# A change to a kernel

A Trainium2 kernel in raw Bass. Each change is traced through the code before it is run; then its result is given, and at the end why.

## The inputs

From the reference program:

~~~python
D_MODEL = 1024
BATCH = 1
SEQ = 512
DEPTH = 2
N_GROUPS = 4
GROUP_WIDTH = D_MODEL // N_GROUPS
D_MIX = N_GROUPS * GROUP_WIDTH
HEAD_DIM = 64
N_HEADS_G = GROUP_WIDTH // HEAD_DIM
RWKV_LORA = 32
RWKV_DECAY_SCALE = math.exp(-0.5)
RWKV_LNX_EPS = 64e-5
RWKV_IN = 3 * GROUP_WIDTH + 2 * RWKV_LORA
RWKV_COLS = RWKV_IN + GROUP_WIDTH
BRANCH_COLS = 4 * GROUP_WIDTH
W_IN_COLS = RWKV_COLS + 3 * BRANCH_COLS
CONV_WIDTH = 3
MOBA_BLOCK = 256
MOBA_TOPK = 3
MOBA_QBLOCK = 128
RET_CHUNK = 128
REL_BUCKETS = 32
REL_MAX_DIST = 128
NORM_EPS = 1e-6
kernel_name = "hymba_style_rwkv7_conv_moba_retnet_hybrid"
_drawn_inputs = setup_inputs
def setup_inputs(seed: int = 0) -> dict:
    key = jax.random.key(seed)
    ks = jax.random.split(key, 17)
    f32 = jnp.float32
    nrm = lambda k, shape: jax.random.normal(k, shape, f32)
    G, L = GROUP_WIDTH, RWKV_LORA
    return {
        "x": nrm(ks[0], (BATCH, SEQ, D_MODEL)),
        "norm_w": 1.0 + 0.02 * nrm(ks[1], (DEPTH, D_MODEL)),
        "w_in": nrm(ks[2], (DEPTH, D_MODEL, W_IN_COLS)) * D_MODEL ** -0.5,
        "w_out": nrm(ks[3], (DEPTH, D_MIX, D_MODEL)) * D_MIX ** -0.5,
        "rwkv_mu": jax.random.uniform(ks[4], (DEPTH, RWKV_IN), f32),
        "rwkv_w0": 0.5 * nrm(ks[5], (DEPTH, G)),
        "rwkv_w2": nrm(ks[6], (DEPTH, L, G)) * 0.5 * L ** -0.5,
        "rwkv_a0": 0.5 * nrm(ks[7], (DEPTH, G)),
        "rwkv_a2": nrm(ks[8], (DEPTH, L, G)) * 0.5 * L ** -0.5,
        "rwkv_k_k": 0.85 + 0.05 * nrm(ks[9], (DEPTH, G)),
        "rwkv_k_a": 1.0 + 0.05 * nrm(ks[10], (DEPTH, G)),
        "rwkv_r_k": 0.1 * nrm(ks[11], (DEPTH, N_HEADS_G, HEAD_DIM)),
        "rwkv_lnx_w": 1.0 + 0.02 * nrm(ks[12], (DEPTH, G)),
        "rwkv_lnx_b": 0.02 * nrm(ks[13], (DEPTH, G)),
        "conv_w": nrm(ks[14], (DEPTH, CONV_WIDTH, G)) * CONV_WIDTH ** -0.5,
        "rel_bias": 0.5 * nrm(ks[15], (REL_BUCKETS, N_HEADS_G)),
        "final_norm_w": 1.0 + 0.02 * nrm(ks[16], (D_MODEL,)),
    }
def setup_inputs(seed=0):
    import zlib
    import numpy as np
    out = dict(_drawn_inputs(seed))
    spreads = {}
    factors = {'rwkv_k_k': 8.0,
     'rwkv_lnx_w': 6.953,
     'rwkv_lnx_b': 6.882,
     'final_norm_w': 8.165,
     'rel_bias': 3.522}
    for name, (base, spread) in spreads.items():
        noise = np.random.default_rng([zlib.crc32(name.encode()), seed]).standard_normal(out[name].shape)
        drawn = base * np.exp(spread * noise) if base else spread * noise
        out[name] = __import__('jax').numpy.asarray(drawn.astype(out[name].dtype))
    for name, factor in factors.items():
        out[name] = (out[name] * factor).astype(out[name].dtype)
    return out
~~~

## The kernel

This version passes the check below. Parts that the changes do not touch are left out, as marked.

~~~python
import math
from contextlib import ExitStack
import numpy as np
import concourse.bass as bass
from concourse import mybir
F32 = mybir.dt.float32
F32R = mybir.dt.float32r
I32 = mybir.dt.int32
U8 = mybir.dt.uint8
ALU = mybir.AluOpType
ACT = mybir.ActivationFunctionType
AX_X = mybir.AxisListType.X
P = 128
DEPTH = 2
T = 512
D = 1024
G = 256
HEADS = 4
N = 64
NT = T // P
KT = D // P
CH = 64
NCH = T // CH
MATS = NT * HEADS
# ... lines 25 to 27 left out
NORM_EPS = 1e-6
# ... lines 29 to 31 left out
LEVELS = [16, 32]
RAW, HI, LO = 2, 4, 4
DIST = T + P
PITCH = CH * CH + CH
RWKV, CONV, MOBA, RET = 0, 1088, 2112, 3136
TILE_COLS = {"wa": 768, "rwkv_g0": 832, "rwkv_g1": 960}
for _base, _names in ((RWKV, ("r", "k", "v")), (CONV, ("cb", "cc", "ch", "conv_g")),
                      (MOBA, ("mq", "mk", "mv", "moba_g")), (RET, ("rq", "rk", "rv", "ret_g"))):
    for _i, _n in enumerate(_names):
# ... lines 41 to 54 stand in the diff
    return sum(high_on_pool(j) == on_pool for j in range(i))
MU, W0, A0, KKP, KAP, RKP, LNW, LNB, CONVW = 0, 7, 9, 11, 13, 15, 17, 19, 21
# ... lines 57 to 68 left out
PARTS = ((0, 1), (2,), (3,))
# ... lines 70 to 76 left out
    out, at = [], 0
# ... lines 78 to 83 left out
def layer_steps():
    s = [("k_pair",)]
    s += [("shift", "k0"), ("shift", "k1"), ("kk_input",), ("shift", "wa"), ("shift", "r0"), ("kk_square",),
          ("kk_norm",), ("kk_unit", 0), ("lora_tanh",), ("shift", "r1"), ("kk_unit", 1), ("lora",), ("shift", "v0"), ("decay_scan",), ("shift", "v1"),
# ... lines 88 to 97 stand in the diff
    after[0] += [("retain_state",), ("retain_scores", 0)]
    after[1] += [("centre_v",), ("inverse_eye",)]
    after[2] += [("retain_values", 0), ("retain_out", 0), ("retain_scores", 1)]
    after[4] += [("retain_values", 1), ("retain_out", 1)]
# ... lines 102 to 108 stand in the diff
        mid[12 + c].insert(0, ("chain", c))
    after[9] += [("ret_root",), ("ret_recip", 0)]
# ... lines 111 to 119 left out
    for i, step in [(10, ("ret_recip", 1)), (11, ("ret_recip", 2)), (12, ("ret_recip", 3)), (13, ("ret_finish", 0)), (14, ("ret_finish", 1)),
                    (21, ("conv_taps", 0)), (24, ("conv_taps", 1)), (22, ("ln_recip", 0)), (23, ("ln_recip", 1)), (25, ("ln_recip", 2)), (26, ("ln_recip", 3)),
                    (26, ("ln_scale", 0)), (27, ("ln_scale", 1)), (28, ("rwkv_finish", 0))]:
        after[i].append(step)
    for i in range(slots):
        step, job = last[i // 2], project_name(last[i // 2])
# ... lines 126 to 132 left out
def project_name(step):
    kind = step[0]
    if kind == "gate":
        return f"{step[1]}_g{step[2]}"
    if kind in ("conv_c", "conv_h", "conv_b"):
# ... lines 138 to 142 left out
def bank_jobs():
    turns = [(f"h{t}{a}", 4 + (2 * t + a) % 4, 1) for t in range(NT) for a in range(2)]
# ... lines 145 to 153 stand in the diff
    def any6(name, readers=1, banks=(2, 3, 4, 5, 6, 7)):
        layer.append((name, banks[turn[0] % len(banks)], readers))
        turn[0] += 1
    for step in STEPS:
        kind = step[0]
# ... lines 159 to 170 left out
        elif kind == "lora":
            for n in ("zw0", "za0", "zw1", "za1"):
                any6(n)
        elif kind == "bonus":
# ... lines 175 to 188 stand in the diff
            layer += [(f"y{step[1]}_0", 5, 1), (f"y{step[1]}_1", 6, 1)]
        elif kind == "inverse_yt":
# ... lines 191 to 226 left out
def trunk_kernel(nc, x, norm_w, w_in, w_out, rwkv_mu, rwkv_w0, rwkv_w2, rwkv_a0, rwkv_a2, rwkv_k_k,
# ... lines 228 to 232 left out
    for part, names in (("pro", pro), ("layer", per_layer)):
# ... lines 234 to 236 left out
        for name, bank, readers in names:
# ... lines 238 to 242 left out
        part = "pro" if layer < 0 else "layer"
        bank, nf, nr, readers = place[part, name]
# ... lines 245 to 248 left out
    with ExitStack() as ctx:
        def sb(name, shape, dt=F32):
            return ctx.enter_context(nc.sbuf_tensor(name, shape, dt))
        bank = [ctx.enter_context(nc.psum_tensor(f"bank{i}", [P, 512], F32)) for i in range(8)]
        XY = sb("x_or_y", [P, KT, T])
        act_hi = sb("act_hi", [P, KT, T], F32R)
        act_lo = sb("act_lo", [P, KT, T], F32R)
        w_raw = sb("w_raw", [P, RAW, KT, P])
        w_hi = sb("w_hi", [P, HI, KT, P], F32R)
        w_lo = sb("w_lo", [P, LO, KT, P], F32R)
        PG = 1040
# ... lines 260 to 273 left out
        def page(i, n=1):
            return pages[:, i * PG:(i + n - 1) * PG + 1024]
        def pair(i):
            return page(i).rearrange("p (a t) -> p a t", a=2)
# ... lines 278 to 284 left out
        R, K, V, TH, TA, KN, PI = (pair(i) for i in (0, 1, 2, 3, 4, 5, 7))
        Pd = pages[:, 6 * PG:7 * PG].rearrange("p (a c t) -> p a c t", a=2, c=NCH)
        AR = pages[:, 8 * PG:8 * PG + 2048].rearrange("p (x a t) -> p x a t", x=2, a=2)
# ... lines 288 to 294 stand in the diff
        SC = pages[:, 16 * PG:16 * PG + MATS * 256].rearrange("p (m c) -> p m c", m=MATS)
        MQ, MK = pair(4), pair(7)
        Ti, TiT = (page(i).rearrange("p (s j c) -> p s j c", s=2, j=2 * HEADS) for i in (3, 5))
        Xe = {n: XY[:, k:k + 2].rearrange("p s (j c) -> p s j c", c=CH) for n, k in zip(LEVELS, (4, 2))}
        RQ, RK = pair(21), pair(22)
# ... lines 300 to 304 left out
        first_pair = pages[:, 0:2 * D].rearrange("p (k r c) -> p k r c", k=KT, r=2)
        par_rows = page(24)[0:N_ROWS, 0:DEPTH * P].rearrange("r (l c) -> r l c", l=DEPTH)
# ... lines 307 to 313 stand in the diff
        first_sq, sq_base = small[:, 28:32], small[:, 32:36]
# ... lines 315 to 322 left out
        LNS, RY, RSQ = pair(11), pair(8), pair(24)
        sem = {}
        def s(name):
            if name not in sem:
                sem[name] = ctx.enter_context(nc.semaphore(name))
            return sem[name]
        bank_full = [s(f"bank{i}_full") for i in range(8)]
        bank_read = [s(f"bank{i}_read") for i in range(8)]
        SIGNALS = {
# ... lines 332 to 334 left out
            "decay_exp": 4, "beta": 1, "kappa": 1, "alpha": 3, "rho": 3, "rkv": 2, "pads": 1, "blocks_done": 1, "blocks_turned": 1, "ret_prefix": 1, "conv_tap": 2, "ln_scaled": 2, "ln_affine": 2,
# ... lines 336 to 342 stand in the diff
        def full(job, layer):
            b, nf, _, _ = locate(job, layer)
            return bank_full[b], nf + 1
        def read(job, layer, n=None):
            b, _, nr, readers = locate(job, layer)
            return bank_read[b], nr + (readers if n is None else n)
        def ps(job, layer):
            return bank[locate(job, layer)[0]]
        def done(job, layer):
            return bank_read[locate(job, layer)[0]]
# ... lines 353 to 364 stand in the diff
            return s(f"w_loaded{i % RAW}"), 16 * (i // RAW)
# ... lines 366 to 369 left out
        def _(sp):
            def load(dst, src, name):
                sp.dma_start(dst, src).then_inc(s(name), 16)
            a1 = COL["ident"][1]
            load(norm_row, norm_w[0:1, :], "norm_loaded")
            n_stream = len(STREAM)
            def load_weights(i):
                layer, j = divmod(i, n_stream)
                if i >= 2 + RAW:
                    sp.wait_ge(s("w_split"), i - RAW + 1)
                n = 2 * LORA if STREAM[j] == "wa" else P
                if j < len(TILES):
                    c = TILE_COLS[TILES[j]]
                    dst, src = w_raw[:, i % RAW, :, 0:n], w_in[layer, :, c:c + n]
                else:
                    a, pair = divmod(j - len(TILES), 4)
                    k = Y_ORDER[2 * pair]
                    dst = w_raw[:, i % RAW].rearrange("p k c -> p (k c)").rearrange("p (j c) -> p j c", j=2)
                    src = w_out[layer, k * P:(k + 2) * P, a * T:(a + 1) * T]
                sp.dma_start(dst, src.rearrange("(k p) c -> p k c", p=P)).then_inc(s(f"w_loaded{i % RAW}"), 16)
            def load_first_pair(a):
                k, c = slice(a * KT // 2, (a + 1) * KT // 2), TILE_COLS["k0"]
                dst = first_pair[:, k].rearrange("p k r c -> p k (r c)")
# ... lines 393 to 426 left out
            def blocks_out(layer):
                sp.wait_ge(*read("scores311", layer))
                for c in range(2):
                    load(chunk_rows(a_scratch, c, 0, MATS), SC[head_rows(c), :, 128:192], "a_out")
                sp.wait_ge(s("a_out"), 32 * (layer + 1))
                load(A_blk, blocks_of(a_scratch), "blocks_in")
# ... lines 433 to 454 left out
            for layer in range(DEPTH):
                while i < (layer + 1) * n_stream:
                    j = i - layer * n_stream
                    if j == len(TILES) + 4:
                        sp.wait_ge(*full("moba_y1", layer))
                        weight = norm_w[layer + 1] if layer < DEPTH - 1 else final_norm_w
                        load(norm_next, weight.partition_broadcast(P), "next_loaded")
                        for n, t in enumerate(ROW_ORDER):
                            sp.wait_ge(*at("y_split", layer, 2 * n + 2))
                            if layer > 0:
                                sp.wait_ge(s("x_spill"), 16 * NT * layer)
# ... lines 466 to 468 left out
                    if i == 12:
# ... lines 470 to 484 stand in the diff
                    for k in range(3):
                        load_weights(i)
                        i += 1
                    for t in range(NT):
                        sp.wait_ge(*read(f"o1_{t}", layer))
                        load(x_scratch[t], x_rows[:, t, :], "x_spill")
            for t in range(NT):
                for a in range(2):
                    sp.wait_ge(*at(f"h_rows{a}", DEPTH, t + 1))
                    sp.dma_start(out[0, t * P:(t + 1) * P, a * T:(a + 1) * T], h_rows(t, a)).then_inc(s("stored"), 16)
            sp.wait_ge(s("stored"), 16 * 2 * NT)
        @block.gpsimd
        def _(pool):
# ... lines 498 to 502 left out
            H = KT // 2
# ... lines 504 to 517 stand in the diff
                        pool.wait_ge(*raw_in(i, a))
                        pool.tensor_tensor(w_hi[:, i % HI, k, 0:n], raw, one.unsqueeze(2).to_broadcast([P, H, n]), ALU.mult).then_inc(s("w_high_pool"), 1)
                        pool.wait_ge(s("w_high_pool"), 2 * highs_before(i, True) + a + (i == 0))
                    else:
                        pool.wait_ge(s("w_high"), 2 * highs_before(i, False) + a + 1)
                    low = w_hi[:, i % HI, k, n:2 * n] if lora else w_lo[:, i % LO, k, :]
# ... lines 524 to 529 stand in the diff
            mm = pe.matmul
            def begin(job, layer):
                b, nf, nr, _ = locate(job, layer)
                if nr > 0:
                    pe.wait_ge(bank_read[b], nr)
                return bank[b]
            def end(ins, job, layer):
                ins.then_inc(bank_full[locate(job, layer)[0]], 1)
# ... lines 538 to 559 left out
            for layer in range(DEPTH):
                in_quarters = set()
# ... lines 562 to 569 stand in the diff
                    mm(b[:, :], hi, act_hi[:, k, :], start=n == 0, stop=False)
# ... lines 571 to 576 stand in the diff
                        end(ins, job, layer)
                def quarter(job, q):
# ... lines 579 to 612 left out
                def k_pair():
# ... lines 614 to 625 left out
                    k_part("k1", 0, range(4, 8))
                    if layer == 0:
# ... lines 628 to 633 stand in the diff
                def copy(job):
                    project(job)
                def gate(group, p):
                    project(f"{group}_g{p}")
                def conv_c(p):
                    project(f"cc{p}")
                def conv_h(p):
# ... lines 641 to 654 left out
                def lora():
# ... lines 656 to 660 left out
                def bonus():
                    for p in range(2):
# ... lines 663 to 673 stand in the diff
                        else:
                            pe.wait_ge(*at({"kap": "kappa", "bet": "beta", "alp": "alpha"}[what], layer))
                        b = begin(f"rows_{what}{p}", layer)
                        for t in range(NT):
                            ins = pe.transpose(b[:, t * P:(t + 1) * P], src[:, p, t * P:(t + 1) * P], ident)
                        end(ins, f"rows_{what}{p}", layer)
                def scores(t):
# ... lines 681 to 717 left out
                def inverse_yt(n):
# ... lines 719 to 723 left out
                    for j, odd, c in IMAGE:
# ... lines 725 to 727 left out
                        ins = mm(banks[c][o, j * CH:(j + 1) * CH], Xe[n][r, c, j, :], TiT[r, c, j, :], start=True, stop=True)
                        if j == 2 * HEADS - 1 and odd:
# ... lines 730 to 737 stand in the diff
                        last = qb == PARTS[u % len(PARTS)][-1]
                        for hh in range(2):
# ... lines 740 to 743 left out
                def attend_turn(u):
                    first, n = unit_first(u), len(unit_blocks(u))
                    for hh in range(2):
# ... lines 747 to 750 left out
                                ins = pe.transpose(b[:, c:c + P], PB[:, hh, c:c + P], ident)
                        end(ins, f"pt{u}_{hh}", layer)
# ... lines 753 to 760 stand in the diff
                    for qb, c0, w in unit_blocks(u):
# ... lines 762 to 791 left out
                def chunk_gh():
# ... lines 793 to 840 left out
                def chunk_y():
# ... lines 842 to 844 left out
                    for p in range(2):
                        for t in range(NT):
                            for hh in range(2):
                                for c in range(2):
                                    n, r, o = 2 * t + c, head_rows(hh), head_rows(hh ^ c)
                                    if n > 0:
                                        ins = mm(ps(f"y{c}", layer)[o, (p * NT + t) * CH:(p * NT + t + 1) * CH], ST[r, p, n, :],
                                                 AR[r, 1, p, chunk_place(n) * CH:(chunk_place(n) + 1) * CH], start=False, stop=True, skip_group_check=True)
# ... lines 853 to 860 stand in the diff
                        hs = slice(h * N, (h + 1) * N)
# ... lines 862 to 865 left out
                def retain_scores(p):
# ... lines 867 to 899 left out
                def out_rows(q, ts):
                    i = layer * len(STREAM) + len(TILES) + q
                    a, pair = divmod(q, 4)
                    hi, lo = (w[:, i % n].rearrange("p k c -> p (k c)") for w, n in ((w_hi, HI), (w_lo, LO)))
                    pe.wait_ge(s("w_split"), i + 1)
                    for j in range(2):
# ... lines 906 to 909 left out
                        for t in ts:
                            tc = slice(t * P, (t + 1) * P)
                            first, last = pair == 0 and j == 0, pair == 3 and j == 1
# ... lines 913 to 923 left out
                def out_end():
# ... lines 925 to 931 left out
                    if layer < DEPTH - 1:
                        turn(1, layer + 1)
# ... lines 934 to 940 stand in the diff
                           chain=chain, chunk_y=chunk_y, retain_state=retain_state, retain_scores=retain_scores, retain_values=retain_values,
# ... lines 942 to 946 left out
        def _(act):
# ... lines 948 to 955 left out
            for two in (0, 2):
                for t in (two, two + 1):
                    act.wait_ge(s(f"x_loaded{t}"), 16)
                    go(page(12), page(17 + t), ACT.Square, scale=D ** -0.5, accum_out=mean_sq[:, t:t + 1]).then_inc(s("x_mean"), 1)
# ... lines 960 to 963 left out
                if two == 0:
                    act.wait_ge(*raw_in(1, 0))
                    go(w_hi[:, 1, 0:KT // 2, :], raw_of(1, slice(0, KT // 2), P), ACT.Copy).then_inc(s("w_high_first"), 1)
# ... lines 967 to 982 stand in the diff
                    dst = {"k": K, "r": R, "v": V}[job[0]][:, int(job[1]), :] if job != "wa" else WA
# ... lines 984 to 987 left out
                    if job == "wa":
                        go(WLOW, ps(job, layer)[n:2 * n, :], ACT.Copy).then_inc(done(job, layer), 1)
                        act.wait_ge(*read(job, layer))
                        go(dst[0:n], WSUM, ACT.Identity, scale=der[0:n, layer, c:c + 1]).then_inc(s("wa_scaled"), 1)
                    else:
                        go(dst[0:n], ps(job, layer)[0:n, :], ACT.Identity, scale=der[0:n, layer, c:c + 1]).then_inc(done(job, layer), 1)
                    if job != "r0":
                        weight_high(job, layer)
                def kk_input():
# ... lines 997 to 1002 left out
                def kk_norm():
# ... lines 1004 to 1006 left out
                def lora_tanh():
# ... lines 1008 to 1013 left out
                def lora():
                    for p in range(2):
                        for z, dst, c in (("zw", TH, HW0), ("za", TA, HA0)):
                            act.wait_ge(*full(f"{z}{p}", layer))
                            go(dst[:, p, :], ps(f"{z}{p}", layer)[:, :], ACT.Tanh, scale=0.5, bias=der[:, layer, c + p:c + p + 1])\
                                .then_inc(done(f"{z}{p}", layer), 1)
                def decay_exp():
                    for p in range(2):
                        act.wait_ge(*at("decay_sum", layer, p + 1))
                        src = TH[:, p, :].rearrange("p (c t) -> p c t", t=CH)
                        go(Pd[:, p, :, 1:CH + 1], src, ACT.Exp, scale=-0.5 * DECAY).then_inc(s("decay_exp"), 1)
                        go(PI[:, p, :], TH[:, p, :], ACT.Exp, scale=0.5 * DECAY).then_inc(s("decay_exp"), 1)
                def factors(part):
                    for p in range(2) if part == 2 else ():
                        act.wait_ge(*full(f"kk{p}", layer))
                        act.wait_ge(*at("rkv", layer, p + 1))
                        go(stat_hi[:, p, :], R[:, p, :], ACT.Copy).then_inc(s("rkv_high"), 1)
                def gate(group, p):
                    k = {"rwkv": 0, "conv": 2, "moba": 4, "ret": 6}[group] + p
                    job = f"{group}_g{p}"
                    act.wait_ge(*full(job, layer))
                    if layer > 0:
# ... lines 1036 to 1059 stand in the diff
                        if what == "alp":
                            for t in range(NT):
                                ins = go(BA[:, t * HEADS + 2 * p:t * HEADS + 2 * p + 2, 1, :],
# ... lines 1063 to 1070 stand in the diff
                        act.wait_ge(s("x_spill"), 16 * NT * layer)
                    else:
                        act.wait_ge(s("const_b"), 16 * 6)
                    for n in LEVELS:
                        go(Xe[n].rearrange("p s j c -> p (s j) c"), const("eye64").unsqueeze(1).to_broadcast([P, 4 * HEADS, CH]), ACT.Copy)\
                            .then_inc(s("eye_set"), 1)
                def inverse_out(name, to):
                    for g in range(2):
                        act.wait_ge(*full(f"{name}_{g}", layer))
                        go(to[:, g], ps(f"{name}_{g}", layer)[:, :].rearrange("p (j c) -> p j c", j=2 * HEADS), ACT.Copy)\
                            .then_inc(done(f"{name}_{g}", layer), 1)
# ... lines 1082 to 1100 left out
                def conv_h(p):
# ... lines 1102 to 1140 left out
                    go(stat_hi[:, p, :], ps(f"ret_y{p}", layer)[:, :], ACT.Square).then_inc(s("ret_high"), 1)
# ... lines 1142 to 1180 left out
                def row_norm(t):
# ... lines 1182 to 1188 left out
                    go(h_rows(t, 0), h_rows(t, 0), ACT.Copy, scale=rms[:, t:t + 1]).then_inc(s("h_rows0"), 1)
                def out_end():
# ... lines 1191 to 1199 left out
                    if layer < DEPTH - 1:
                        high(2, layer + 1)
# ... lines 1202 to 1208 stand in the diff
                           ln_square=ln_square, ln_scale=ln_scale, ln_var=ln_var, ret_root=ret_root, split_y=split_y, out=out, out_end=out_end)
                for name, *args in STEPS:
# ... lines 1211 to 1213 left out
        def _(dve):
            tt, ts, stt = dve.tensor_tensor, dve.tensor_scalar, dve.scalar_tensor_tensor
# ... lines 1216 to 1259 left out
            for layer in range(DEPTH):
# ... lines 1261 to 1435 left out
                def chunk_gh():
# ... lines 1437 to 1450 left out
                def chunk_q():
                    rho = AR[:, 1].rearrange("p a (b o x i) -> p a b o x i", o=2, x=2, i=CH)
                    for c in range(2):
# ... lines 1454 to 1458 left out
                        ins.then_inc(done(f"q{c}", layer), 1)
                def chain(c):
# ... lines 1461 to 1464 left out
                    ins.then_inc(done(f"chain{c}", layer), 1)
# ... lines 1466 to 1480 stand in the diff
                        ins = tt(RST[:, :, c, :], RST[:, :, c, :], RST[:, :, c - 1, :], ALU.add)
# ... lines 1482 to 1484 left out
                def retain_scores(p):
                    for hh in range(2):
                        job = f"rs{2 * p + hh}"
                        dve.wait_ge(*full(job, layer))
                        tt(RSB[:, hh, :].rearrange("p (c t) -> p c t", c=NT), ps(job, layer)[:, :].rearrange("p (c t) -> p c t", c=NT),
                           const("causal").unsqueeze(1).to_broadcast([P, NT, P]), ALU.mult).then_inc(done(job, layer), 1)
                def centre_v():
# ... lines 1492 to 1495 left out
                    stt(by_head, v_sum[:, :].unsqueeze(2).to_broadcast([P, MATS, N]), -1.0 / N, by_head, ALU.mult, ALU.add).then_inc(s("v_centred"), 1)
                def ret_stat():
# ... lines 1498 to 1501 left out
                def ret_recip(i):
# ... lines 1503 to 1506 left out
                def ret_finish(p):
# ... lines 1508 to 1564 left out
                run = dict(shift=shift, kk_input=kk_input, ret_low=lambda: stat_low("ret", RSQ),
                           ln_square=lambda: stat_low("ln", LNS), kk_unit=kk_unit, decay_scan=decay_scan, factors=factors, bonus=bonus,
# ... lines 1567 to 1573 stand in the diff
                    if name in run:
                        run[name](*args)
def shape_constants():
# ... lines 1577 to 1592 left out
    ret_eps = np.concatenate([NORM_EPS * gamma[2 * p + i[:, None] // N] ** (-2.0 * pos[None, :]) for p in range(2)], axis=1)
# ... lines 1594 to 1607 left out
def kernel(**inputs):
# ... lines 1609 to 1613 left out
    def give(name, a):
        a = _np.ascontiguousarray(a)
        arrays[f"in_{name}_dram"] = a
        args.append(nc.dram_tensor(f"in_{name}_dram", a.shape, mybir.dt.from_np(a.dtype), kind="ExternalInput").ap())
# ... lines 1618 to 1621 left out
    args.append(nc.dram_tensor("x_scratch", (NT, P, D), F32, kind="Internal").ap())
    args.append(nc.dram_tensor("bias_scratch", (HEADS, P, DIST + 1), F32, kind="Internal").ap())
    for n in ("a_scratch", "t_scratch", "tt_scratch"):
        args.append(nc.dram_tensor(n, (2 * MATS, PITCH), F32, kind="Internal").ap())
    args.append(nc.dram_tensor("out_0_dram", (1, T, D), F32, kind="ExternalOutput").ap())
# ... lines 1627 to 1629 left out
~~~

## The check

Each version is built for the chip and then run in the instruction-level simulator with its race detector on. The run must end, and the outputs must be finite and agree with the reference within bounds. A version can fail by a data race, a semaphore race, a deadlock, NaN or inf, wrong values, a read of memory that it has not written, or a refusal by the build. The simulator fills memory that was never written with NaN and refuses most reads of bytes that still belong to an earlier tile.

## Change 1, to the kernel above

~~~diff
--- before.py
+++ after.py
@@ -41,14 +41,16 @@
         for _p in range(2):
             TILE_COLS[f"{_n}{_p}"] = _base + G * _i + P * _p
 TILES = ["k0", "k1", "wa", "r0", "r1", "v0", "v1", "rwkv_g0", "rwkv_g1",
-         "rq0", "rq1", "rk0", "rk1", "rv0", "rv1", "ret_g0", "ret_g1",
-         "mq0", "mq1", "mk0", "mk1", "mv0", "mv1", "moba_g0", "moba_g1",
+         "rq0", "rq1", "rk0", "rk1", "rv0", "rv1", "mv0", "mv1", "ret_g0", "ret_g1",
+         "mq0", "mk0", "mq1", "mk1", "moba_g0", "moba_g1",
          "cc0", "cc1", "ch0", "ch1", "cb0", "cb1", "conv_g0", "conv_g1"]
 LAST_TILE = TILES[-1]
+WIDE = ("rv0", "rv1", "mv0", "mv1")
 OUT_SLOTS = [f"out{q}" for q in range(8)]
 OUT_EARLY = (0, 1, 2, 4, 5, 6)
 STREAM = TILES + OUT_SLOTS
-POOL_HIGH = ("mv0", "mv1", "moba_g0", "moba_g1")
+POOL_HIGH = ("mq1", "mk1", "moba_g0", "moba_g1")
+HIGH_BEHIND = {"ret_g0": "mq0", "ret_g1": "mk0"}
 def high_on_pool(i):
     return i < HI or STREAM[i % len(STREAM)] in POOL_HIGH
 def highs_before(i, on_pool):
@@ -88,10 +90,11 @@
           ("decay_exp",), ("factors", 0), ("gate", "rwkv", 0), ("factors", 1), ("gate", "rwkv", 1), ("factors", 2)]
     s += [("copy", "rq0"), ("copy", "rq1"), ("bonus",), ("rotate", "rq0"), ("scores", 0),
           ("copy", "rk0"), ("rotate", "rq1"), ("scores", 1), ("copy", "rk1"), ("rotate", "rk0"), ("to_rows", "v"), ("scores", 2),
-          ("copy", "rv0"), ("rotate", "rk1"), ("scores", 3), ("copy", "rv1"), ("to_rows", "kap"), ("to_rows", "bet"), ("block_rows", 0),
-          ("gate", "ret", 0), ("to_rows", "rv"), ("to_rows", "alp"), ("block_rows", 1), ("gate", "ret", 1), ("to_rows", "rk"),
+          ("wide", 0, 0), ("wide", 0, 1), ("rotate", "rk1"), ("scores", 3), ("wide", 0, 2), ("wide", 0, 3),
+          ("to_rows", "kap"), ("to_rows", "bet"), ("block_rows", 0), ("wide", 1, 0), ("wide", 1, 1), ("wide_out", 0), ("wide_out", 1),
+          ("to_rows", "alp"), ("block_rows", 1), ("wide", 1, 2), ("wide", 1, 3), ("wide_out", 2), ("wide_out", 3), ("to_rows", "rk"),
           ("block_rows", 2)]
-    last = [("copy", j) for j in ("mq0", "mq1", "mk0", "mk1", "mv0", "mv1")] + [("gate", "moba", 0), ("gate", "moba", 1)]
+    last = [("gate", "ret", 0), ("gate", "ret", 1)] + [("copy", j) for j in ("mq0", "mk0", "mq1", "mk1")] + [("gate", "moba", 0), ("gate", "moba", 1)]
     last += [("conv_c", 0), ("conv_c", 1), ("conv_h", 0), ("conv_h", 1), ("conv_b", 0), ("conv_b", 1), ("gate", "conv", 0), ("gate", "conv", 1)]
     slots = 2 * len(last)
     mid, after = [[] for _ in range(slots)], [[] for _ in range(slots)]
@@ -102,7 +105,7 @@
     after[5] += [("ret_low",)]
     for i, step in [(3, ("chunk_b",)), (INV0, ("inverse_x", 16)), (INV0 + 1, ("inverse_y", 16)), (INV0 + 2, ("inverse_yt", 16)),
                     (INV0 + 3, ("inverse_x", 32)), (INV0 + 4, ("inverse_yt", 32)), (9, ("ret_stat",)), (10, ("chunk_uw",)),
-                    (11, ("chunk_gh",)), (12, ("to_rows", "mv")), (14, ("chunk_q",)), (17, ("chunk_y1",)),
+                    (11, ("chunk_gh",)), (14, ("chunk_q",)), (17, ("chunk_y1",)),
                     (20, ("chunk_y",)), (21, ("ln_square",)), (22, ("ln_var",))]:
         mid[i].append(step)
     for c in range(1, NCH - 1):
@@ -145,9 +148,9 @@
     pro = [("nw0", 2, 0), ("nw1", 3, 0)] + turns + [("params0", 4, 1), ("params1", 5, 1)]
     layer = []
     projections = []
-    def proj(name, readers):
+    def proj(name, readers, bank=None):
         if name not in projections:
-            at = 2 if name == "wa" else (len(projections) - (len(projections) > 2)) % 2
+            at = bank if bank is not None else 2 if name == "wa" else (len(projections) - (len(projections) > 2)) % 2
             layer.append((name, at, readers))
             projections.append(name)
     turn = [0]
@@ -175,14 +178,14 @@
             any6("bonus0"), any6("bonus1")
         elif kind == "to_rows":
             for p in range(2):
-                if step[1] == "mv":
-                    layer.append((f"rows_mv{p}", 5 + p, 1))
-                else:
-                    any6(f"rows_{step[1]}{p}")
+                any6(f"rows_{step[1]}{p}", 1, (2, 3, 4, 5, 6, 7) if step[1] == "v" else (4, 5, 6, 7))
         elif kind == "scores":
             for p in range(2):
                 for hh in range(2):
-                    any6(f"scores{step[1]}{p}{hh}")
+                    any6(f"scores{step[1]}{p}{hh}", 1, (2, 3, 4, 5, 6, 7) if step[1] < 3 else (4, 5, 6, 7))
+        elif kind == "wide":
+            if step[1] == 0:
+                proj(f"wide{step[2]}", 2, step[2])
         elif kind == "inverse_x":
             layer += [(f"x{step[1]}_0", 5, 1), (f"x{step[1]}_1", 6, 1)]
         elif kind == "inverse_y":
@@ -288,7 +291,7 @@
         WA = page(10)[:, 0:T]
         WLOW, WSUM = half(10, 1)[0:2 * LORA], half(24, 1)[0:2 * LORA]
         KF = pair(24)
-        RRAW, MVRAW = pair(24), pair(10)
+        RRAW = pair(24)
         BA = pages[:, 11 * PG:11 * PG + 2048].rearrange("p (m x i) -> p m x i", m=MATS, x=2)
         rows = {n: page(i).rearrange("p (t c) -> p t c", t=NT)
                 for n, i in (("bet", 13), ("kap", 14), ("v", 15), ("mv", 2), ("rv", 23), ("rk", 20))}
@@ -307,7 +310,7 @@
         mask_words = page(11)[:, 0:len(LEVELS) * CH].bitcast(I32)
         A_blk, T_blk, TT_blk, AT_prod = (page(6)[:, 256 * i:256 * (i + 1)].rearrange("p (i j) -> p i j", i=BLK) for i in range(4))
         zeros = pages[:, 9 * PG:10 * PG]
-        eps_page = page(2)
+        eps_page = page(10)
         norm_next = page(2)
         row_sum, row_scale, row_max = small[:, 0:4], small[:, 4:8], small[:, 20:24]
         mean_sq, root, rms = small[:, 8:12], small[:, 12:16], small[:, 16:20]
@@ -336,7 +339,7 @@
             "rotated": 4, "logit_max": 16, "prob": 16, "prob_norm": 16, "first_state": 1, "ln_sq": 2,
             "ret_sq": 2, "ret_root": 2, "y_hi": KT, "y_split": KT, "y_conv": 2, "y_ret": 2, "y_rwkv": 2,
             "conv_pad": 1, "wa_scaled": 1, "wa_mixed": 1, "v_centred": 1, "kk_high": 2, "kk_split": 2, "rkv_high": 2, "rkv_split": 2,
-            "ret_high": 2, "ret_split": 2, "ln_high": 2, "ln_split": 2, "eye_set": len(LEVELS),
+            "ret_high": 2, "ret_split": 2, "ln_high": 2, "ln_split": 2, "eye_set": len(LEVELS), "half_used": 2, "half_split": 2,
         }
         def at(name, layer, n=None):
             return s(name), layer * SIGNALS[name] + (SIGNALS[name] if n is None else n)
@@ -353,12 +356,23 @@
         def head_rows(hh):
             return slice(64 * hh, 64 * hh + 64)
         def used(job, layer):
+            if job in WIDE:
+                return full(f"wide{NT - 1}", layer)
             if job not in OUT_SLOTS:
                 return full(job, layer)
             q = OUT_SLOTS.index(job)
             if q in OUT_EARLY:
                 return at("out_used", layer, OUT_EARLY.index(q) + 1)
             return full(f"o0_{ROW_ORDER[-1]}" if q == 3 else f"o1_{NT - 1}", layer)
+        def free(i, a):
+            before, name = divmod(i - HI, len(STREAM)), STREAM[i % len(STREAM)]
+            if a == 0 and name == WIDE[-1]:
+                return at("half_used", before[0], 1)
+            if a == 0 and name == "ret_g0":
+                return at("half_used", before[0], 2)
+            return used(STREAM[before[1]], before[0])
+        def wide_column(name, layer):
+            return (layer * len(STREAM) + STREAM.index(name)) % HI * P
         def raw_in(i, a):
             if i < 2:
                 return s(f"first_loaded{a}"), 16
@@ -470,15 +484,13 @@
                         clear_inverses()
                     if i == 14:
                         skew_bias()
+                    if j == TILES.index("mq0"):
+                        blocks_out(layer)
                     if j == TILES.index("mk0"):
-                        blocks_out(layer)
-                    if j == TILES.index("mv0"):
+                        sp.wait_ge(*full("za1", layer))
+                        load(eps_page, ret_eps, "ret_eps")
+                    if j == TILES.index("mq1"):
                         inverses_back(layer)
-                    if j == TILES.index("mq0"):
-                        sp.wait_ge(*full("rows_v1", layer))
-                        for p in range(2):
-                            sp.wait_ge(*read(f"bonus{p}", layer))
-                        load(eps_page, ret_eps, "ret_eps")
                     load_weights(i)
                     i += 1
                 if layer < DEPTH - 1:
@@ -504,14 +516,14 @@
             pool.wait_ge(s("units"), 3)
             n_stream = len(STREAM)
             for i in range(DEPTH * n_stream):
-                if i >= HI:
-                    before = divmod(i - HI, n_stream)
-                    pool.wait_ge(*used(STREAM[before[1]], before[0]))
+                halves_alone = STREAM[i % n_stream] in (WIDE[-1], "ret_g0")
                 lora = STREAM[i % n_stream] == "wa"
                 n = 2 * LORA if lora else P
                 for a in range(2):
                     k = slice(a * H, (a + 1) * H)
                     raw = raw_of(i, k, n)
+                    if i >= HI and (a == 0 or halves_alone):
+                        pool.wait_ge(*free(i, a))
                     if (i, a) == (1, 0):
                         pool.wait_ge(s("w_high_first"), 1)
                     elif high_on_pool(i):
@@ -524,6 +536,8 @@
                     ins = pool.tensor_tensor(low, raw, w_hi[:, i % HI, k, 0:n].bitcast(F32), ALU.subtract)
                     if i < 2 and a == 0:
                         ins.then_inc(s("w_half"), 1)
+                    if halves_alone and a == 0:
+                        ins.then_inc(s("half_split"), 1)
                 ins.then_inc(s("w_split"), 1)
         @block.tensor
         def _(pe):
@@ -562,8 +576,13 @@
                 def product(job, n):
                     i = layer * len(STREAM) + STREAM.index(job)
                     if n == 0:
+                        if job == "ret_g0":
+                            pe.wait_ge(*at("half_split", layer, 2))
+                        else:
+                            pe.wait_ge(s("w_split"), i + 1)
+                        begin(job, layer)
+                    if n == 4 and job == "ret_g0":
                         pe.wait_ge(s("w_split"), i + 1)
-                        begin(job, layer)
                     k = Y_ORDER[n] if job == LAST_TILE else n
                     b = ps(job, layer)
                     hi, lo = w_hi[:, i % HI, k, :], w_lo[:, i % LO, k, :]
@@ -571,6 +590,8 @@
                     if job != "wa":
                         mm(b[:, :], lo, act_hi[:, k, :], start=False, stop=False)
                     ins = mm(b[:, :], hi, act_lo[:, k, :], start=False, stop=n == KT - 1)
+                    if job == "rk1" and n == 3:
+                        ins.then_inc(s("half_used"), 1)
                     if job == LAST_TILE and n < KT - 1:
                         ins.then_inc(s("h_used"), 1)
                     if n == KT - 1:
@@ -628,6 +649,22 @@
                         params()
                     k_part("k0", 2, range(8))
                     k_part("k1", 2, range(8))
+                def wide(part, t):
+                    i = layer * len(STREAM) + STREAM.index(WIDE[0])
+                    if t == 0:
+                        pe.wait_ge(s("w_split"), i + 3 + part)
+                    if t == 0 and part == 0:
+                        pe.wait_ge(*at("half_split", layer, 1))
+                    b = begin(f"wide{t}", layer) if part == 0 else ps(f"wide{t}", layer)
+                    o, tc = b[:, :].rearrange("p (s c) -> p s c", c=P), slice(t * P, (t + 1) * P)
+                    for n in range(part * KT // 2, (part + 1) * KT // 2):
+                        mm(o, act_hi[:, n, tc], w_hi[:, :, n, :], start=n == 0, stop=False)
+                        mm(o, act_hi[:, n, tc], w_lo[:, :, n, :], start=False, stop=False)
+                        ins = mm(o, act_lo[:, n, tc], w_hi[:, :, n, :], start=False, stop=n == KT - 1)
+                    if part == 1:
+                        end(ins, f"wide{t}", layer)
+                    elif t == NT - 1:
+                        ins.then_inc(s("half_used"), 1)
                 def shift(job):
                     if job not in ("k0", "k1"):
                         project(job)
@@ -663,11 +700,9 @@
                         pe.wait_ge(*at("rkv_split", layer, p + 1))
                         split_mean(f"bonus{p}", p)
                 def to_rows(what):
-                    src = {"v": V, "kap": PI, "bet": TA, "alp": AR[:, 0], "mv": MVRAW, "rv": MVRAW, "rk": RK}[what]
-                    for p in range(2):
-                        if what in ("mv", "rv"):
-                            pe.wait_ge(*read(f"{what}{p}", layer))
-                        elif what == "rk":
+                    src = {"v": V, "kap": PI, "bet": TA, "alp": AR[:, 0], "rk": RK}[what]
+                    for p in range(2):
+                        if what == "rk":
                             pe.wait_ge(*at("rotated", layer, 3 + p))
                         elif what == "v":
                             pe.wait_ge(*read(f"v{p}", layer))
@@ -730,8 +765,8 @@
                             end(ins, f"yt{n}_{c}", layer)
                 def attend_scores(u):
                     p = u // len(PARTS)
-                    if u == 0:
-                        for j in ("mq0", "mq1", "mk0", "mk1"):
+                    if u % len(PARTS) == 0:
+                        for j in (f"mq{p}", f"mk{p}"):
                             pe.wait_ge(*read(j, layer))
                     banks = [begin(f"s{u}_{hh}", layer) for hh in range(2)]
                     for qb, c0, w in unit_blocks(u):
@@ -753,8 +788,8 @@
                 def attend_values(u):
                     p, part = divmod(u, len(PARTS))
                     if u == 0:
-                        for q in range(2):
-                            pe.wait_ge(*read(f"rows_mv{q}", layer))
+                        for t in range(NT):
+                            pe.wait_ge(*read(f"wide{t}", layer))
                     for hh in range(2):
                         pe.wait_ge(*read(f"pt{u}_{hh}", layer))
                     yb = begin(f"moba_y{p}", layer) if part == 0 else ps(f"moba_y{p}", layer)
@@ -853,8 +888,9 @@
                                     if p == 1 and t == NT - 1 and hh == 1:
                                         end(ins, f"y{c}", layer)
                 def retain_state():
+                    for t in range(NT):
+                        pe.wait_ge(*read(f"wide{t}", layer))
                     for q in range(2):
-                        pe.wait_ge(*read(f"rows_rv{q}", layer))
                         pe.wait_ge(*read(f"rows_rk{q}", layer))
                     b = begin("ret_state", layer)
                     for h in range(HEADS):
@@ -934,7 +970,7 @@
                     out_rows(7, [2])
                     out_rows(6, [3]).then_inc(s("out_used"), 1)
                     out_rows(7, [3])
-                run = dict(k_pair=k_pair, quarter=quarter, shift=shift, copy=copy, gate=gate, conv_c=conv_c, conv_h=conv_h,
+                run = dict(k_pair=k_pair, quarter=quarter, wide=wide, shift=shift, copy=copy, gate=gate, conv_c=conv_c, conv_h=conv_h,
                            conv_b=conv_b, kk_square=kk_square, lora=lora, bonus=bonus, to_rows=to_rows, scores=scores,
                            inverse_x=inverse_x, inverse_y=inverse_y, inverse_yt=inverse_yt, attend_scores=attend_scores,
                            attend_turn=attend_turn, attend_values=attend_values, chunk_b=chunk_b, chunk_uw=chunk_uw, chunk_gh=chunk_gh, chunk_q=chunk_q, chunk_y1=chunk_y1,
@@ -967,16 +1003,17 @@
             for l in range(DEPTH):
                 act.wait_ge(*full(f"params{l}", -1))
                 go(par[:, l, :], ps(f"params{l}", -1)[:, 0:N_ROWS], ACT.Copy).then_inc(done(f"params{l}", -1), 1)
-            def weight_high(job, layer):
-                i = layer * len(STREAM) + STREAM.index(job) + HI
-                if i >= DEPTH * len(STREAM) or high_on_pool(i):
-                    return
-                act.wait_ge(*used(job, layer))
-                act.wait_ge(*raw_in(i, 0))
+            def tile_high(i, halves=(0, 1)):
                 n = 2 * LORA if STREAM[i % len(STREAM)] == "wa" else P
-                for a in range(2):
+                for a in halves:
+                    act.wait_ge(*free(i, a))
+                    act.wait_ge(*raw_in(i, a))
                     k = slice(a * KT // 2, (a + 1) * KT // 2)
                     go(w_hi[:, i % HI, k, 0:n], w_raw[:, i % RAW, k, 0:n], ACT.Copy).then_inc(s("w_high"), 1)
+            def weight_high(job, layer):
+                i = layer * len(STREAM) + (STREAM.index(HIGH_BEHIND[job]) if job in HIGH_BEHIND else STREAM.index(job) + HI)
+                if i < DEPTH * len(STREAM) and not high_on_pool(i):
+                    tile_high(i)
             for layer in range(DEPTH):
                 def shift(job):
                     act.wait_ge(*full(job, layer))
@@ -1036,24 +1073,42 @@
                         act.wait_ge(s("x_spill"), 16 * NT * layer)
                     go(XY[:, k, :], ps(job, layer)[:, :], ACT.Tanh, scale=0.5).then_inc(done(job, layer), 1)
                     weight_high(job, layer)
+                def wide(part, t):
+                    if (part, t) == (0, NT - 1):
+                        tile_high(layer * len(STREAM) + STREAM.index("ret_g0"), (0,))
+                def wide_out(t):
+                    i = layer * len(STREAM) + STREAM.index("ret_g0")
+                    if t == NT - 1:
+                        tile_high(i, (1,))
+                    act.wait_ge(*full(f"wide{t}", layer))
+                    if t == 0:
+                        for p in range(2):
+                            act.wait_ge(*read(f"bonus{p}", layer))
+                    for p in range(2):
+                        c = wide_column(f"mv{p}", layer)
+                        ins = go(rows["mv"][:, t, p * P:(p + 1) * P], ps(f"wide{t}", layer)[:, c:c + P], ACT.Copy)
+                    ins.then_inc(done(f"wide{t}", layer), 1)
+                    if t == NT - 1:
+                        tile_high(i + 1)
                 def copy(job):
+                    if job == "rk1":
+                        tile_high(layer * len(STREAM) + STREAM.index(WIDE[-1]), (0,))
                     act.wait_ge(*full(job, layer))
                     p = int(job[2])
                     if job == "rq0":
                         act.wait_ge(*at("kappa", layer))
                     if job[:2] == "rk":
                         act.wait_ge(*at("rotated", layer, 1 + p))
-                    if job == "rv0":
-                        act.wait_ge(*full("za1", layer))
                     if job in ("mq0", "mk0"):
                         act.wait_ge(*full("scores311", layer))
-                    if job == "mv0":
-                        act.wait_ge(*full("rows_rv1", layer))
-                    dst = {"mq": MQ, "mk": MK, "mv": MVRAW, "rv": MVRAW}.get(job[:2], RRAW)[:, p, :]
+                    dst = {"mq": MQ, "mk": MK}.get(job[:2], RRAW)[:, p, :]
                     go(dst, ps(job, layer)[:, :], ACT.Copy).then_inc(done(job, layer), 1)
-                    weight_high(job, layer)
+                    if job == "rk1":
+                        tile_high(layer * len(STREAM) + STREAM.index(WIDE[-1]), (1,))
+                    else:
+                        weight_high(job, layer)
                 def to_rows(what):
-                    for p in range(2) if what != "rv" else ():
+                    for p in range(2):
                         job = f"rows_{what}{p}"
                         act.wait_ge(*full(job, layer))
                         src = ps(job, layer)[:, :]
@@ -1063,8 +1118,6 @@
                                          src[:, t * P:(t + 1) * P].rearrange("p (h n) -> p h n", h=2), ACT.Copy)
                             ins.then_inc(done(job, layer), 1)
                         else:
-                            if what == "mv":
-                                act.wait_ge(*read(f"ret_ms{1}", layer))
                             go(rows[what][:, :, p * P:(p + 1) * P], src.rearrange("p (t c) -> p t c", t=NT), ACT.Copy).then_inc(done(job, layer), 1)
                 def inverse_eye():
                     if layer > 0:
@@ -1202,7 +1255,7 @@
                         high(3, layer + 1)
                     weight_high("out6", layer)
                     weight_high("out7", layer)
-                run = dict(shift=shift, kk_input=kk_input, kk_norm=kk_norm, lora_tanh=lora_tanh, lora=lora, factors=factors,
+                run = dict(wide=wide, wide_out=wide_out, shift=shift, kk_input=kk_input, kk_norm=kk_norm, lora_tanh=lora_tanh, lora=lora, factors=factors,
                            decay_exp=decay_exp, gate=gate, copy=copy, to_rows=to_rows,
                            inverse_eye=inverse_eye, inverse_y=inverse_y, inverse_yt=inverse_yt, attend_scores=attend_scores, attend_turn=attend_turn, conv_c=conv_c, conv_h=conv_h, conv_b=conv_b, chunk_b=chunk_b,
                            chunk_uw=chunk_uw, chunk_y=chunk_y, retain_state=retain_state, retain_out=retain_out,
@@ -1466,15 +1519,12 @@
                 def chunk_y():
                     dve.wait_ge(*full("y1", layer))
                     dve.tensor_copy(y_chunks[head_rows(1), :, 1, :], ps("y1", layer)[head_rows(0), :].rearrange("p (n i) -> p n i", i=CH)).then_inc(done("y1", layer), 1)
-                def to_rows(what):
-                    if what != "rv":
-                        return
+                def wide_out(t):
                     decay = const("k_decay").rearrange("p (h t) -> p t h", h=HEADS)
-                    for p in range(2):
-                        dve.wait_ge(*full(f"rows_rv{p}", layer))
-                        tt(rows["rv"][:, :, p * P:(p + 1) * P].rearrange("p t (h n) -> p t h n", h=2),
-                           ps(f"rows_rv{p}", layer)[:, :].rearrange("p (t h n) -> p t h n", t=NT, h=2),
-                           decay[:, :, 2 * p:2 * p + 2].unsqueeze(3).to_broadcast([P, NT, 2, N]), ALU.mult).then_inc(done(f"rows_rv{p}", layer), 1)
+                    c = wide_column("rv0", layer)
+                    dve.wait_ge(*full(f"wide{t}", layer))
+                    tt(rows["rv"][:, t, :].rearrange("p (h n) -> p h n", h=HEADS), ps(f"wide{t}", layer)[:, c:c + G].rearrange("p (h n) -> p h n", h=HEADS),
+                       decay[:, t, :].unsqueeze(2).to_broadcast([P, HEADS, N]), ALU.mult).then_inc(done(f"wide{t}", layer), 1)
                 def retain_state():
                     dve.wait_ge(*read("ret_state", layer))
                     for c in range(1, NT - 1):
@@ -1567,7 +1617,7 @@
                            gate=gate, scores=scores, block_rows=block_rows, inverse_x=inverse_x, rotate=rotate,
                            attend_scores=attend_scores, attend_norm=attend_norm, attend_out=attend_out, conv_c=conv_c, conv_h=conv_h, conv_taps=conv_taps, conv_b=conv_b,
                            conv_out=conv_out, chunk_gh=chunk_gh, chunk_q=chunk_q, chain=chain, chunk_y=chunk_y,
-                           to_rows=to_rows, retain_state=retain_state, retain_scores=retain_scores, centre_v=centre_v, ret_stat=ret_stat, ret_recip=ret_recip, ret_finish=ret_finish,
+                           wide_out=wide_out, retain_state=retain_state, retain_scores=retain_scores, centre_v=centre_v, ret_stat=ret_stat, ret_recip=ret_recip, ret_finish=ret_finish,
                            ln_recip=ln_recip, ln_scale=ln_scale, rwkv_finish=rwkv_finish, split_y=split_y,
                            out=out, out_end=out_end, decay_exp=pads)
                 for name, *args in STEPS:
~~~

### Trace

1. Hunks in order.
- `TILES`: order changes; `WIDE`, `POOL_HIGH` and `HIGH_BEHIND` set which engine writes `w_hi` and when.
- `layer_steps`: `wide` and `wide_out` steps replace the rv copies and rows; `last` is reordered; mid[12] loses `to_rows mv`.
- `bank_jobs`: `wide0..3` go to banks 0..3 with 2 readers; rows and scores 3 go to banks 4..7.
- Buffers: `MVRAW` is removed; `eps_page` moves from page 2 to page 10.
- Semaphores: `half_used` and `half_split`, 2 per layer; `used`, `free`, `wide_column`.
- SP: `blocks_out`, the eps load and `inverses_back` are tied to new names.
- Pool: `free(i, a)` waits, `half_split`.
- PE: `product`, `wide`, `to_rows`, `attend_scores`, `attend_values`, `retain_state`.
- ACT: `tile_high`, `wide`, `wide_out`, `copy`, `to_rows`.
- DVE: `wide_out` replaces `to_rows`.

2. Indices. rk0=11, rk1=12, rv0=13, rv1=14, mv0=15, mv1=16, ret_g0=17, ret_g1=18, mq0=19, mk0=20, mq1=21, mk1=22, moba_g0=23, moba_g1=24, cc0=25, conv_g1=32; the stream has 41 entries. Wide slots in layer 0 are 13..16 mod 4 = 1,2,3,0, so `wide_column` gives rv0=128, mv0=384, mv1=0. In layer 1, 54..57 give 2,3,0,1: rv0=256, rv1=384, mv0=0, mv1=128. DVE reads `c:c+G`: 128:384, then 256:512. Both lie inside 512 columns and hold rv0 then rv1.

3. Does ACT write highs in stream order, as `highs_before(i, False)` assumes? The job+4 rule covers rq0→13, rq1→14, rk0→15. `copy("rk1")` writes 16 in two halves, `wide(0,3)` writes 17 half 0, `wide_out(3)` writes 17 half 1 and then 18. gate ret 0→19 and gate ret 1→20. mq0→23 and mk0→24 return as Pool tiles; 21 and 22 are Pool tiles as well. mq1→25, mk1→26, moba_g0→27. The order stays monotone with two increments per tile. Pool count at tile 21: tiles 0..3 gave 7 increments, tile 21's first makes 8, and the wait is 2*4+0=8. Both agree.

4. Can a half be overwritten while still read? Tile 16 half 0 replaces rk1 half 0. `free(16,0)` waits `half_used` 1, set on rk1's n==3 last matmul, whose predecessors on PE complete in program order (the Trainium skill, TensorE). Half 1 waits `full(rk1)`. Tile 17 half 0 replaces rv0 half 0: `half_used` 2 comes from `wide(0,3)`, after all four part-0 loops. Part 1 reads n=4..7 only. Half 1 and tiles 18, 19, 20 wait `full("wide3")` through `used`. Pool repeats the same waits, with `halves_alone` adding the a=1 one. Closed.

5. Are wide operands ready? `wide(0,0)` waits `w_split` ≥ 13+3=16, tiles 0..15, plus `half_split` ≥ 1, tile 16 half 0. Part 1 waits 17. ret_g0 waits `half_split` 2 at n==0 and `w_split` 18 at n==4. In layer 1 the values are 57, 3, 58, 4 and 59. Pool's low write follows its `w_high` wait, so the high is covered through it.

6. Can loading cycle? SP load i waits `w_split` ≥ i-1. Load 16 needs tile 14 split, which needs rq1 used and ACT's high at `copy rq1`. Load 17 needs tile 15, whose high is at `copy rk0`. Load 18 needs tile 16: rk1 full. ACT in `copy rk1` first waits rk1's n=3, which needs only tile 12 and bank 1 read. Load 19 needs `read("scores311")` and tile 17's half 1, hence wide3 full; scores 3 and both wide parts need neither load 19 nor a later one. ACT asks for 19 only at gate ret 0. The eps wait on `full("za1")` is long past. `inverses_back` stays at index 21 and `blocks_out` at index 19, as before. No cycle in printed lines.

7. Banks. There are 13 projections before wide: rk0 on bank 0, rk1 on bank 1. wide0 and wide1 begin after those reads. After 17 projections ret_g0 takes (17-1)%2=0 and ret_g1 bank 1, each beginning after both readers. Between parts the open banks 0..3 must see no `start`: scores 3 precedes wide2 but is already on 4..7; kap, bet and alp use 4..7, and rk also. The accumulation stays intact. Four scores in succession on four banks remain distinct, and their begins wait only for earlier ACT or DVE reads.

8. Would begin of wide2 or wide3 wait for a reader stuck behind wide? Earlier bank 2/3 users are scores 1 and 2 and older jobs. ACT's older jobs on these banks precede its `wide`; DVE has no `wide` entry. Closed.

9. Two readers per wide bank: ACT copies mv columns and DVE multiplies rv columns after the same `full("wide{t}")`. Nothing orders them. The PSUM page of the Trainium skill says ScalarE-read against VectorE-read in one bank and quadrant collides on hardware. The memory race itself is read against read, with disjoint columns, so no data ordering is missing. Whether the simulator reports this collision is not shown. It stays open as a risk for B. For the semaphore, each engine adds 1 and `read` waits nr+2, a total only both can meet.

10. Page 2: `rows["mv"]` overlays V. ACT waits `full("wide0")`, which on PE follows the `to_rows v` transposes, and `read(bonus0)` and `read(bonus1)`. Old eps took page 2 on rows_v1 plus the same bonus reads. `norm_next` later waits `full("moba_y1")`, after the attend matmuls. Closed.

11. Page 10: WA is read by lora until za1; the eps load waits `full("za1")`. Old `MVRAW` occupied the page for rv and again for mv until mid[12], past `ret_stat` at mid[9]. Layer 1's WA write follows `out`, which depends on ret_finish. No printed conflict.

12. Consumers: `retain_state` waits four wide reads and rk rows. `attend_values` waits the wide reads. `attend_scores` waits mq0/mk0 at u=0 and mq1/mk1 at u=3, disjoint halves of MQ/MK. mk0 ends in slot 7 and mk1 in slot 11. The lines placing attend steps are left out; a u=3 before slot 11 would hang, but nothing printed shows it. ACT copies in the order mq0, mk0, mq1, mk1; both first ones wait `full("scores311")`.

13. Legality: wide output is [128,4,128], 512 fp32 in one bank; moving `w_hi[:, :, n, :]` is [128,4,128] and stationary is 128×128. ACT and DVE may read PSUM. `decay[:, t, :]` is [128,4] broadcast over 64, matching `[P, HEADS, N]`. wide gives token rows directly, so dropping the transposes keeps the values. Removed names `rows_rv` and `rows_mv` have no printed user left.

14. Weighing: no fault is established. The riskiest access is wide part 1 beside ret_g0's half-0 write, closed by `half_used` at `t == NT - 1` of part 0. The remaining doubts are the unordered pair of PSUM readers and the unseen attend placement. The forecast is a pass.

Verdict before the run: it passes the check (chance of passing: 76 in 100).

### Result

The version failed with a data race.

~~~text
PsumBankConflict: PSUM bank conflict (core 0): DVE READ(bank0) and the earlier Activation READ(bank0) both use PSUM bank 0, partitions 0-31, and nothing orders them: the earlier instruction is Activation instruction #88 and engine DVE is only synchronized with Activation instructions through #81.
Prior Instruction I-5275 : ACT Activation out=[dt.float32@pages_set+2208:[[26000, 128], [1, 128]]] in=[dt.float32@bank0_set:[[512, 128], [1, 128]], 0, 1, 0] func=ActivationFunctionType.Copy  update:S[bank0_read]++1
Current Instruction I-6479 : DVE TensorTensor wait:S[bank0_full]>=7 out=[dt.float32@pages_set+23920:[[26000, 128], [1, 256]]] in=[dt.float32@bank0_set+128:[[512, 128], [1, 256]], dt.float32@constants_set+704:[[2256, 128], [4, 4], [0, 64]]] op=AluOpType.mult  update:S[bank0_read]++1
~~~

## Trying a fix

Step 9 found it and left it open. The message's bank 0 holds `wide0`: Activation #88 is the mv copy, while DVE, synchronized through #81, waits only for `bank0_full` ≥ 7. DVE's `wide_out` must also wait for ACT's increment, `nr + 1`, for every t.

~~~diff
--- before.py
+++ after.py
@@ -1524,4 +1524,5 @@
                     c = wide_column("rv0", layer)
                     dve.wait_ge(*full(f"wide{t}", layer))
+                    dve.wait_ge(*read(f"wide{t}", layer, 1))
                     tt(rows["rv"][:, t, :].rearrange("p (h n) -> p h n", h=HEADS), ps(f"wide{t}", layer)[:, c:c + G].rearrange("p (h n) -> p h n", h=HEADS),
                        decay[:, t, :].unsqueeze(2).to_broadcast([P, HEADS, N]), ALU.mult).then_inc(done(f"wide{t}", layer), 1)
~~~

ACT increments `bank_read` on its second copy, so the count `nr + 1` orders both copies before DVE's read in all four wide banks. DVE's own increment follows its wait, and the total stays `nr + 2`. ACT's `wide_out` needs only earlier steps and the loads, so no cycle is seen. The risk is a hidden fault in the new uses of pages 2 and 10 or in the attend placement. Chance of passing: 77 in 100.

The patched version passed the check.

The run confirms that ordering the two readers of `wide0` to `wide3` removes the conflict, and it shows no second fault in the simulator; it was not run on a chip. That the new wait closes no cycle rests partly on lines left out, such as the code that runs the steps, and the run bears it out. The patch cures the fault and gives up the overlap of ACT's and DVE's reads of a wide bank. "DVE's `wide_out` must also wait" is too strong: an ACT wait for DVE's increment would order them too. The kept `full` wait is redundant, since ACT's copies follow the same wait.

## Why change 1 failed

The deciding rule comes from the PSUM page of the Trainium skill and from the message: two engines may not use one bank and quadrant at once, reads against reads and disjoint columns included. Before the change these values came through separate bank jobs, each with one reading engine: DVE read `rows_rv`, ACT read `rows_mv`, and PE's `begin` for the next job on the bank waited for that reader.

On a chip, overlapping reads raise `PSUM_COLLISION` and mostly return wrong data, so a chip can be harmed too. Whether these two would overlap there was not run.

The trace in hindsight. Step 9 wrote "Nothing orders them", cited the page that names ScalarE-read against VectorE-read as a collision, and then argued "read against read, with disjoint columns, so no data ordering is missing". Columns are irrelevant under that page's rule. The step also said that it was not shown whether the simulator reports this collision, and the text of the check does not name a PSUM bank conflict. The two identical waits on `full(f"wide{t}", layer)`, with both increments after the reads, were enough to decide it.

Step 14's "no fault is established" and its choice of riskiest access are therefore wrong. The access to rank first was the pair of readers on banks 0 to 3. The attend placement left open in step 12 is untouched by the repair, and the patched version ran to the end with it. Recounted, the slot, column and semaphore numbers of steps 2, 3, 5 and 7 hold.

To carry over. When a change gives one quadrant of a PSUM bank accesses from two engines, two reads included, look for waits, direct or through another engine, that put one access after the other. A shared wait on the producing matmul does not order them, and disjoint columns do not excuse the overlap.
